# A change to a kernel

A Trainium2 kernel in raw Bass. Each change is traced through the code before it is run; then its result is given, and at the end why.

## The inputs

From the reference program:

~~~python
D_MODEL = 1024
BATCH = 1
SEQ = 128
DEPTH = 2
DEC_BATCH = 1
DEC_SEQ = 512
PAST_LEN = 128
GRID_W = 64
ROPE_THETA = 10000.0
EPS = 1e-6
Q_BLOCK = 128
N_BRANCH = 4
BRANCH_W = D_MODEL // 4
GDN_HEADS = 4
GDN_DK = BRANCH_W // GDN_HEADS
GDN_DV = BRANCH_W // GDN_HEADS
GDN_CHUNK = 64
CONV_K = 5
DIFF_HEADS = 4
DIFF_DV = BRANCH_W // DIFF_HEADS
DIFF_DQK = DIFF_DV // 2
SGU_GROUPS = 4
SGU_DIM = BRANCH_W // SGU_GROUPS
SPATIAL_CHUNK = 128
GQA_HEADS = 4
GQA_KV_HEADS = 2
GQA_DH = BRANCH_W // GQA_HEADS
N_GROUPS = 4
EXPERTS_PER_GROUP = 4
N_EXPERTS = N_GROUPS * EXPERTS_PER_GROUP
TOP_K_INNER = 2
D_EXPERT = D_MODEL // 4
IN_COLS = sum(IN_WIDTHS)
kernel_name = 'hybrid_diffusion_prefix_trunk'
~~~

The reference program's inputs, by name, type and shape:

~~~text
x_prompt: float32 [1, 128, 1024]
x_sample: float32 [1, 512, 1024]
state_gdn: float32 [1, 2, 2, 4, 64, 64]
cache_diff_k: float32 [1, 2, 128, 4, 64]
cache_diff_v: float32 [1, 2, 128, 4, 64]
cache_gqa_k: float32 [1, 2, 128, 2, 64]
cache_gqa_v: float32 [1, 2, 128, 2, 64]
c: float32 [1, 1024]
c_ctx: float32 [1024]
ada_w: float32 [2, 1024, 6144]
ada_b: float32 [2, 6144]
norm1: float32 [2, 1024]
norm2: float32 [2, 1024]
w_in: float32 [2, 1024, 6928]
gdn_conv: float32 [2, 5, 768]
gdn_a_log: float32 [2, 2, 4]
gdn_dt_bias: float32 [2, 2, 4]
gdn_norm: float32 [2, 64]
diff_lambda: float32 [2, 4, 32]
diff_norm: float32 [2, 64]
sgu_norm: float32 [2, 256]
sgu_ws: float32 [2, 4, 128, 128]
sgu_b: float32 [2, 4, 128]
gqa_qnorm: float32 [2, 64]
gqa_knorm: float32 [2, 64]
w_branch: float32 [2, 4, 256, 1024]
w_out: float32 [2, 1024, 1024]
moe_wg: float32 [2, 1024, 4]
moe_bg: float32 [2, 4]
moe_we: float32 [2, 1024, 16]
moe_be: float32 [2, 16]
moe_w1: float32 [2, 16, 1024, 256]
moe_w3: float32 [2, 16, 1024, 256]
moe_w2: float32 [2, 16, 256, 1024]
final_norm: float32 [1024]
~~~

## The kernel

This version passes the check below. Parts that the changes do not touch are left out, as marked.

~~~python
import math
from contextlib import ExitStack
import numpy as np
import concourse.bass as bass
from concourse import mybir
F32 = mybir.dt.float32
I32 = mybir.dt.int32
ALU = mybir.AluOpType
ACT = mybir.ActivationFunctionType
AX = mybir.AxisListType
P = 128
D = 1024
KD = D // P
# ... lines 14 to 16 left out
NT = T // P
EPS = 1e-6
GRID_W = 64
H = 4
DK = 64
NQKV = 6
CONV = 5
CONV_IN = CTX + LAT + 4 * (CONV // 2)
CONV_OUT = CONV_IN - 2 * (CONV // 2)
QKV_COLS = NQKV * P
TOK_COLS = 2064
GATE_COL = QKV_COLS + TOK_COLS
C_GATE, C_AB, C_QB, C_KB, C_VB, C_U, C_V, C_QD, C_KD, C_VD = 0, 256, 272, 528, 784, 1040, 1296, 1552, 1808, 1936
NE, NG, EPG, FE = 16, 4, 4, 256
HS = 64
HU = 36
MT = HU // 2
NS = 6
VISITS = HU // NS
# ... lines 36 to 42 stand in the diff
    i = np.arange(P)
    lower = (i[:, None] >= i[None, :])
    upper = (i[:, None] <= i[None, :])
    parts, at, where = [], 0, {}
    def put(name, a):
        nonlocal at
        a = np.asarray(a, np.float32).reshape(P, -1)
        where[name] = (at, a.shape[1])
        at += a.shape[1]
        parts.append(a)
    put("ident", np.eye(P))
    put("ones", np.ones((P, P)))
    put("blockones", (i[:, None] // DK) == (i[None, :] // DK))
    put("tri0", upper)
    put("tri1", lower)
    put("neg0", np.where(upper, 0, MASKED))
    put("neg1", np.where(lower, 0, MASKED))
    put("before", i[:, None] < i[None, :])
    masks = []
    for s in LEVELS:
        pair = (i[:, None] // (2 * s)) == (i[None, :] // (2 * s))
# ... lines 64 to 69 stand in the diff
        nf = d // 4
        inv = (np.float32(10000.0) ** (-np.arange(nf, dtype=np.float32) / np.float32(nf))).astype(np.float32)
        ar, ac = row[:, None] * inv[None, :], col[:, None] * inv[None, :]
        c = np.concatenate([np.cos(ar), np.cos(ar), np.cos(ac), np.cos(ac)], 1)
        s = np.concatenate([-np.sin(ar), np.sin(ar), -np.sin(ac), np.sin(ac)], 1)
        put("cos_" + name, c.reshape(NT - 1, P, d).transpose(1, 0, 2))
        put("sin_" + name, s.reshape(NT - 1, P, d).transpose(1, 0, 2))
    put("first", np.tile(4.0 - np.arange(4), (P, 1)))
    put("tile_no", np.tile(np.arange(HU), (P, 1)))
    put("steps", np.tile(HS * np.arange(MAXT), (P, 1)))
# ... lines 80 to 87 left out
MODB = XT + KD * T
PTOK = MODB + 4 * D
MERGED = PTOK
OT = PTOK + NT * D
QPRE = PTOK + NT * TOK_COLS
OALL = QPRE + NQKV * CONV_IN
RING = OALL + NT * D
# ... lines 95 to 97 left out
class Own:
    def __init__(self, eng, sem):
        self.eng, self.sem, self.n = eng, sem, {}
    def tell(self, ins, sem):
        self.n[sem.name] = self.n.get(sem.name, 0) + 1
        ins.then_inc(sem, 1)
        self.eng.wait_ge(sem, self.n[sem.name])
    def link(self, ins):
        self.tell(ins, self.sem)
    def send(self, ins, sem):
        self.n[sem.name] = self.n.get(sem.name, 0) + 1
        ins.then_inc(sem, 1)
    def settle(self, sem):
        self.eng.wait_ge(sem, self.n[sem.name])
def build(nc, a, outs, where):
    ctx = ExitStack()
    ds = bass.ds
    with ctx:
# ... lines 116 to 128 left out
        psum = ctx.enter_context(nc.psum_tensor("psum", [P, 8, 512], F32))
# ... lines 130 to 135 left out
        def c_(name):
            at, w = where[name]
            return consts[:, at:at + w]
        def ar(at, *shape):
            n = int(np.prod(shape))
            v = arena[:, at:at + n]
            if len(shape) == 2:
                v = v.rearrange("p (a b) -> p a b", b=shape[1])
            elif len(shape) == 3:
                v = v.rearrange("p (a b c) -> p a b c", b=shape[1], c=shape[2])
            return v
# ... lines 147 to 156 left out
        ident, ones = c_("ident"), c_("ones")
# ... lines 158 to 166 left out
        Q = {n: ctx.enter_context(nc.semaphore(n)) for n in "scat g0 g1 f0 f1 f2 f3 wa0 wa1 wa2 wa3 wa4 wa5 wb0 wb1 wb2 wb3 wb4 wb5".split()}
# ... lines 168 to 176 left out
        def bc(v, shape, axis):
            return v.unsqueeze(axis).broadcast_to([P, *shape])
# ... lines 179 to 182 left out
        rows = ar(PTOK + NT * D, 6, 256)
# ... lines 184 to 195 left out
        def load_ada_half(sp, S, layer, n):
# ... lines 197 to 199 left out
            src = a["ada_w"][ds(layer, 1), kh * 512:(kh + 1) * 512, i * D:(i + 1) * D]
            sp.dma_start(ada_ring[n % 3], src.rearrange("a (k p) n -> p (a k) n", p=P)).then_inc(S[f"aw{n % 3}"], 16)
# ... lines 202 to 211 left out
        def ada_row(own, S, i, where_of):
            b, c0 = where_of(i)
            add = nc.vector.tensor_tensor(rows[:, i, :], psum[:, b, c0:c0 + 256], ada_b[:, i, :], ALU.add)
# ... lines 215 to 220 left out
        def store_ada(sp, S, layer):
            sp.wait_ge(S["row_done"], 6)
            for c in range(4):
                for st in range(2):
                    sp.dma_start(mod_rows[ds(layer, 1), st, :].rearrange("a (i c j) -> c a i j", i=6, c=4)[c],
                                 rows[CT * c + st:CT * c + st + 1, :, :]).then_inc(S["stored_mod"], 16)
# ... lines 227 to 276 left out
                act.dma_start(h[:, 1:NT, :], a["x_sample"][0].rearrange("(t p) d -> p t d", p=P)).then_inc(S0["loaded"], 16)
                act.dma_start(consts[:, :], a["consts"]).then_inc(S0["loaded"], 16)
                act.dma_start(ids[:, :], a["ids"]).then_inc(S0["loaded"], 16)
                act.wait_ge(S0["loaded"], 64)
# ... lines 281 to 287 stand in the diff
                        "vss")
        M = sems("merge", "lg0 lg1 lg2 h_in wo g1 wa0 wa1 own_a own_v own_p tr_ps tr_done sig up_ps prod sum "
                          "out_ps gprod")
        R = sems("route", "modb own_a own_v std xm xt_ps xt_done w_in lg_ps e_in e_out e2_in e2_out assign "
                          "rank_ps slots stored aw0 aw1 aw2 rows_in mod_ps row_done stored_mod")
        X = sems("exp", "f1 ids_in own_v st0 st1 xt_ps xt_done h_ps sig hdn "
                        "ht_ps ht_done y_ps y_v g2 fused")
        def modulate_tiles(eng_v, own, S, tmp, A_, B_, want=None):
            for t in range(NT):
# ... lines 297 to 301 left out
                own.tell(nc.vector.tensor_tensor(tmp[:, t % 2, :], tmp[:, t % 2, :], B_[:, st, :], ALU.add), S["xm"])
        GW = 256
# ... lines 304 to 310 left out
        def load_gate_weights(sp, sem, chunk):
            at = GATE_COL + chunk * GW
# ... lines 313 to 330 left out
        def gate_filler(pe, S, bank_of):
            issued = [0]
            def fill(n):
                for _ in range(min(n, GITEMS * KD - issued[0])):
                    i, k = issued[0] // KD, issued[0] % KD
                    c, part = i // PER_CHUNK, i % PER_CHUNK
                    if k == 0:
                        if part == 0 and c >= 2:
                            pe.wait_ge(S[f"gw{c % 2}"], 16 * (c // 2))
                        before = [j for j in range(i) if bank_of(j) == bank_of(i)]
                        if before:
                            pe.wait_ge(S["gl_done"], before[-1] + 1)
                    f, half = (part // 2) * P, (part % 2) * HT
                    ins = nc.tensor.matmul(psum[:, bank_of(i), 0:HT], gw[c % 2][:, k, f:f + P],
                                           gate_xt[:, k, half:half + HT], start=(k == 0), stop=(k == KD - 1))
                    if k == KD - 1:
                        ins.then_inc(S["gl_ps"], 1)
                    issued[0] += 1
            return fill
        def gate_evacuator(act, own, S, bank_of):
            copied = [0]
            def evac(n):
                n = min(n, GITEMS)
                for i in range(copied[0], n):
                    act.wait_ge(S["gl_ps"], i + 1)
                    if i >= 3:
                        act.wait_ge(S[f"gs{i % 3}"], 16 * (i // 3))
                    own.send(nc.scalar.activation(gout[:, i % 3, :], psum[:, bank_of(i), 0:HT], ACT.Copy), S["gl_done"])
                copied[0] = max(copied[0], n)
# ... lines 360 to 371 left out
        def load_modb(sp, sem, scale, shift):
            for j, (st, at) in enumerate(((0, scale), (1, scale), (0, shift), (1, shift))):
                sp.dma_start(modb[:, j, :], row_of(l, st, at * D)).then_inc(sem, 16)
        with nc.Block() as block:
# ... lines 376 to 402 left out
            def evacuate(i, copy):
                n, kind, x0, x1, x2 = items[i]
                src = psum[:, 4 + i % 4, :]
# ... lines 406 to 411 left out
            def _(pe):
# ... lines 413 to 420 left out
                def project(i):
                    n, kind, x0, x1, x2 = items[i]
# ... lines 423 to 459 left out
            def _(v):
# ... lines 461 to 468 left out
                for i in range(1, len(items), 2):
                    v.wait_ge(N1["proj_ps"], i + 1)
                    own.send(evacuate(i, lambda o, x: nc.vector.tensor_copy(o, x)), N1["evac_v"])
        qkv = ar(MODB, NQKV, CONV_OUT)
        o_all = ar(OALL, NT, D)
        g0 = RING
        kvtok = ar(g0, NT, 512)
        dtm = ar(g0 + 2560, 2, H, P)
        mm_ = ar(g0 + 3584, 2, H, P)
# ... lines 478 to 485 stand in the diff
        S_ = ar(g0 + 11264, 4, P)
        sig = ar(TMP, 2, CONV_OUT)
        convw = ar(TMP + 1300, CONV, NQKV)
# ... lines 489 to 494 left out
        gcols = sm(300, NT, 16)
        gbk = sm(380, NT, 16)
# ... lines 497 to 501 left out
        def pos(t):
            return 0 if t == 0 else 2 * (CONV // 2) + t * P
        def tiles_of(step):
# ... lines 505 to 518 stand in the diff
                clear(sp, "norm1")
                for k in range(CONV):
                    sp.dma_start(convw[:, k, :], a["gdn_conv"][ds(l, 1), k, :].rearrange("a (c p) -> p (a c)", p=P),
                                 allow_slow_non_contiguous=True).then_inc(G["conv_in"], 16)
                for dst, src in ((dtb, a["gdn_dt_bias"][ds(l, 1)].rearrange("a d h -> (a d h)")),
                                 (alog, a["gdn_a_log"][ds(l, 1)].rearrange("a d h -> (a d h)")),
                                 (gng, a["gdn_norm"][ds(l, 1)].rearrange("a d -> (a d)"))):
                    sp.dma_start(dst, src.partition_broadcast(P)).then_inc(G["tiny_in"], 16)
                move_gates(sp, G, 0, range(16))
                sp.wait_ge(G["s_new"], 8)
                for hf in range(2):
                    for d in range(2):
                        blocks = S_[hf * DK:(hf + 1) * DK, 2 * d:2 * d + 2, hf * DK:(hf + 1) * DK]
                        sp.dma_start(outs["state"][0, ds(l, 1), d, hf::2].rearrange("a c k v -> k (a c) v"), blocks)\
                          .then_inc(G["s_out"], 16)
                sp.wait_ge(G["s_out"], 64)
                for hf in range(2):
                    for d in range(2):
                        blocks = S_[hf * DK:(hf + 1) * DK, 2 * d:2 * d + 2, hf * DK:(hf + 1) * DK]
                        sp.dma_start(blocks, a["state_gdn"][0, ds(l, 1), d, hf::2].rearrange("a c k v -> k (a c) v"))\
                          .then_inc(G["s_in"], 16)
                sp.wait_ge(G["s_in"], 64)
# ... lines 541 to 543 left out
            def _(pe):
                fill = gate_filler(pe, G, gdn_gate_bank)
# ... lines 546 to 557 left out
                for t in range(NT):
                    if t >= 2:
                        pe.wait_ge(G["tr_done"], t - 1)
                    for c in range(4):
                        ins = nc.tensor.transpose(psum[:, 4 + t % 2, c * P:(c + 1) * P],
                                                  qkv[:, 2 + c, pos(t):pos(t) + P], ident)
                    ins.then_inc(G["tr_ps"], 1)
                    if t in (1, 3):
                        fill(KD)
                pe.wait_ge(G["la"], 1)
                for t in range(NT):
                    for d in range(2):
                        nc.tensor.matmul(psum[:, 0, t * 16 + 4 * d:t * 16 + 4 * d + 4], c_(f"tri{d}"),
                                         la[:, t, 4 * d:4 * d + 4], start=True, stop=True)
                    ins = nc.tensor.matmul(psum[:, 0, t * 16 + 8:t * 16 + 16], ones, la[:, t, :], start=True, stop=True)
# ... lines 573 to 579 stand in the diff
                            o = slice(hh * P, (hh + 1) * P)
                            ins = nc.tensor.matmul(psum[:, 4 + d, o],
                                                   la[:, t, 4 * d + hh:4 * d + hh + 1].broadcast_to([P, P]),
# ... lines 583 to 590 stand in the diff
                            pe.wait_ge(G["xt_new"], 2 * nl * step)
                        for d, t in enumerate(tiles):
                            for hh in range(H):
                                base, c = (hh % 2) * DK, hh // 2
                                kt = qkv[base:base + DK, 2 + c, pos(t):pos(t) + P]
                                other = qkv[base:base + DK, col + c, pos(t):pos(t) + P]
                                ins = nc.tensor.matmul(psum[:, first + hh % 2, (2 * d + c) * P:(2 * d + c + 1) * P],
# ... lines 598 to 625 stand in the diff
                                    nc.tensor.matmul(psum[:, 2 + d, o:o + DK], Xt[:, d, hh, :],
                                                     half(T_[:, d, hh, :], s, d), start=True, stop=True)
                                o += 256
                                ins = nc.tensor.matmul(psum[:, 2 + d, o:o + DK], T_[:, d, hh, :],
                                                       half(Xt[:, d, hh, :], s, 1 - d), start=True, stop=True)
                            ins.then_inc(G["u_ps"], 1)
                        fill(FILL_U)
                    pe.wait_ge(G["zero"], 1)
                    if step == 1:
                        pe.wait_ge(G["s_in"], 64)
                    for d, t in enumerate(tiles):
                        pe.wait_ge(G["xt_new"], (step * nl + nl - 1) * 2 + d + 1)
                        for c in range(2):
                            nc.tensor.matmul(psum[:, d, c * P:(c + 1) * P], qkv[:, 2 + c, pos(t):pos(t) + P],
# ... lines 640 to 643 left out
                        ins.then_inc(G["ksqs_ps"], 1)
                    fill(FILL_S)
                    for d, t in enumerate(tiles):
                        pe.wait_ge(G["r_new"], 2 * step + d + 1)
# ... lines 648 to 650 left out
                        ins.then_inc(G["y_ps"], 1)
                    fill(FILL_Y)
                    for d, t in enumerate(tiles):
                        pe.wait_ge(G["y_done"], 2 * step + d + 1)
                        pe.wait_ge(G["kd"], 2 * step + d + 1)
                        if step < NT - 1:
                            pe.wait_ge(G["gsub"], H * (2 * step + d + 3))
# ... lines 658 to 660 left out
                        ins.then_inc(G["st_ps"], 1)
# ... lines 662 to 664 left out
                        ins.then_inc(G["my_ps"], 1)
                fill(GITEMS * KD)
            @block.scalar
            def _(act):
                own = Own(act, G["own_a"])
                evac = gate_evacuator(act, own, G, gdn_gate_bank)
# ... lines 671 to 678 left out
                for c in range(4):
# ... lines 680 to 682 left out
                    own.tell(nc.scalar.activation(sig[:, c % 2, :], qkv[:, c, :], ACT.Square), G["sq"])
# ... lines 684 to 687 left out
                    evac(9 + c)
                act.wait_ge(G["ab_abs"], 1)
                own.link(nc.scalar.activation(abe, abx, ACT.Exp))
                own.tell(nc.scalar.activation(abe, abe, ACT.Ln, bias=one_col), G["ab_exp"])
                for t in range(NT):
                    act.wait_ge(G["tr_ps"], t + 1)
                    own.tell(nc.scalar.activation(kvtok[:, t, :], psum[:, 4 + t % 2, :], ACT.Copy), G["tr_done"])
                    evac(13 + t // 2)
                act.wait_ge(G["gcols"], 1)
# ... lines 697 to 718 stand in the diff
                        own.send(nc.scalar.activation(y_[:, d, :], psum[:, 2 + d, 0:256], ACT.Copy), G["y_done"])
                    evac(FILL_PRE + FILL_STEP * (step + 1) // KD)
                evac(GITEMS)
                act.wait_ge(G["oreduced"], 1)
# ... lines 723 to 725 left out
            def _(v):
# ... lines 727 to 731 left out
                own.tell(vec.memset(o_all[:, :, 0:256], 0.0), G["zero"])
                for c in range(NQKV):
                    own.link(vec.tensor_scalar(qkv[:, c, :], qpre[:, c, 0:CONV_OUT], conv_w(c, 0), None, ALU.mult))
                    for k in range(1, CONV):
                        ins = vec.scalar_tensor_tensor(qkv[:, c, :], qpre[:, c, k:k + CONV_OUT], conv_w(c, k),
                                                       qkv[:, c, :], ALU.mult, ALU.add)
                        (own.link if k < CONV - 1 else lambda x: own.tell(x, G["conv"]))(ins)
                own.link(vec.tensor_copy(ab, ptok[:, :, C_AB:C_AB + 16]))
                own.link(vec.tensor_tensor(ab[:, :, 0:8], ab[:, :, 0:8], bc(dtb, [NT, 8], 1), ALU.add))
                own.tell(vec.scalar_tensor_tensor(abx, ab, -1.0, ab, ALU.mult, ALU.min), G["ab_abs"])
                v.wait_ge(G["sqrt"], 1)
                for c in range(4):
                    v.wait_ge(G["sqrt"], c + 1)
                    own.link(vec.reciprocal(sig[:, c % 2, :], sig[:, c % 2, :]))
                    own.tell(vec.tensor_tensor(qkv[:, c, :], qkv[:, c, :], sig[:, c % 2, :], ALU.mult), G["qkn"])
                v.wait_ge(G["ab_exp"], 1)
                own.link(vec.scalar_tensor_tensor(la, ab[:, :, 0:8], 0.0, abe[:, :, 0:8], ALU.max, ALU.add))
                own.link(vec.tensor_tensor(la, la, bc(alog, [NT, 8], 1), ALU.mult))
                own.tell(vec.tensor_scalar(la, la, -1.0, None, ALU.mult), G["la"])
                own.link(vec.scalar_tensor_tensor(abx[:, :, 8:16], ab[:, :, 8:16], 0.0, abe[:, :, 8:16],
                                                  ALU.min, ALU.subtract))
# ... lines 753 to 761 stand in the diff
                        for hh in range(H):
                            own.send(vec.scalar_tensor_tensor(
# ... lines 764 to 771 stand in the diff
                    v.wait_ge(G["kk_ps"], step + 1)
                    for d in range(2):
                        own.send(vec.tensor_tensor(heads(bt[:, d]), prod(0, d), heads(dtm[:, d]), ALU.mult), G["bt"])
# ... lines 775 to 793 stand in the diff
                                         G["x_new"])
                            x = halves(Xt[:, d], s, 1 - d)
                            own.send(vec.tensor_tensor(x, x, blocks(psum[:, 2 + d, 256:512], s), ALU.subtract),
                                     G["xt_new"])
                    hd = lambda x: x.rearrange("p (a b) -> p a b", a=H)
                    for d, t in enumerate(tiles):
                        v.wait_ge(G["ksqs_ps"], 2 * step + d + 1)
                        egb = bc(eg[:, t, 4 * d:4 * d + 4], [H, DK], 2)
                        own.link(vec.tensor_tensor(hd(r_[:, d, :]), hd(psum[:, d, 0:256]), egb, ALU.mult))
                        own.send(vec.tensor_tensor(r_[:, d, :], kvtok[:, t, 256:512], r_[:, d, :], ALU.subtract),
                                 G["r_new"])
                    for d, t in enumerate(tiles):
                        egb = bc(eg[:, t, 4 * d:4 * d + 4], [H, DK], 2)
                        own.link(vec.tensor_tensor(hd(oq[:, d, :]), hd(psum[:, d, 256:512]), egb, ALU.mult))
                    for d, t in enumerate(tiles):
                        v.wait_ge(G["st_ps"], 2 * step + d + 1)
                        if step == 1 and d == 0:
                            v.wait_ge(G["s_in"], 64)
                        for c in range(2):
                            for hf in range(2):
                                q = slice(hf * DK, (hf + 1) * DK)
                                hh = 8 + 4 * d + 2 * c + hf
# ... lines 816 to 819 left out
                    for d, t in enumerate(tiles):
                        v.wait_ge(G["my_ps"], 2 * step + d + 1)
# ... lines 822 to 825 left out
                v.wait_ge(G["osum"], 1)
                own.tell(vec.tensor_reduce(oss, otmp.rearrange("p t (h d) -> p (t h) d", h=H), AX.X, ALU.add),
                         G["oreduced"])
                v.wait_ge(G["ostd"], 1)
                own.link(vec.reciprocal(oss, oss))
                for t in range(NT):
                    own.link(vec.tensor_tensor(oA(t), oA(t), bc(oss[:, t * H:(t + 1) * H], [H, DK], 2), ALU.mult))
                    own.link(vec.tensor_tensor(oA(t), oA(t), bc(gng, [H, DK], 1), ALU.mult))
# ... lines 834 to 837 left out
            @block.gpsimd
            def _(g):
                own = Own(g, G["own_p"])
# ... lines 841 to 849 stand in the diff
                        if step:
                            g.wait_ge(G["st_ps"], 2 * (step - 1) + d + 1)
                        own.send(nc.gpsimd.tensor_tensor(
                            kd_[:, d, :].rearrange("p (a b) -> p a b", a=H),
                            kvtok[:, t, 0:256].rearrange("p (a b) -> p a b", a=H),
                            bc(ekd[:, t, 4 * d:4 * d + 4], [H, DK], 2), ALU.mult), G["kd"])
                    for s in range(nl):
                        for d in range(2):
                            if s == 0:
# ... lines 859 to 868 stand in the diff
        qk = ar(g0, 7, QK_COLS)
        vcb, vcd = ar(g0 + 5376, 256), ar(g0 + 5632, 128)
        kcb, kcd = ar(g0 + 5760, 256), ar(g0 + 6016, 128)
        E2 = [ar(g0 + 6144, 2, 640), ar(TMP, 2, 640)]
        PT = [ar(g0 + 7424, 5, P), ar(TMP + 1280, 5, P)]
        ws = ar(g0 + 8064, H, P)
        wsT = ar(g0 + 8576, H, P)
        vn = ar(g0 + 9088, NT, 256)
        qdn = ar(g0 + 10368, NT, 384)
        rt1 = ar(MODB, NT, 512)
        rt2 = ar(MODB + 2560, 512)
        cb, sb_ = (c_(f"{x}_b").rearrange("p (t d) -> p t d", d=32) for x in ("cos", "sin"))
        cd, sd = (c_(f"{x}_d").rearrange("p (t d) -> p t d", d=64) for x in ("cos", "sin"))
# ... lines 882 to 903 left out
        with nc.Block() as block:
            @block.sync
            def _(sp):
                clear(sp, "gdn")
                for dst, src in ((qg, a["gqa_qnorm"]), (kg, a["gqa_knorm"]), (dng, a["diff_norm"]), (sgn, a["sgu_norm"])):
                    sp.dma_start(dst, src[ds(l, 1)].rearrange("a d -> (a d)").partition_broadcast(P)).then_inc(B["in_b"], 16)
# ... lines 910 to 915 left out
                for dst, src in ((kcb, a["cache_diff_k"]), (vcb, a["cache_diff_v"]), (kcd, a["cache_gqa_k"]),
                                 (vcd, a["cache_gqa_v"])):
                    sp.dma_start(dst, src[0, ds(l, 1)].rearrange("a s h d -> (a s) (h d)")).then_inc(B["in_ws"], 16)
                for dst, src in ((outs["dk"], ptok[:, 0, C_KB:C_KB + 256]), (outs["dv"], ptok[:, 0, C_VB:C_VB + 256]),
                                 (outs["gv"], ptok[:, 0, C_VD:C_VD + 128])):
                    sp.dma_start(dst[0, ds(l, 1)].rearrange("a s h d -> (a s) (h d)"), src).then_inc(B["ctx_out"], 16)
# ... lines 922 to 929 left out
            def _(pe):
                tr = nc.tensor.transpose
                fill = gate_filler(pe, B, att_gate_bank)
# ... lines 933 to 966 left out
                def scores(i):
                    for n in units_of[i]:
# ... lines 969 to 971 left out
                        if j < H:
                            hh = 2 * j + u
                            chunk, kchunk, base, w = hh // 4, 4 + hh // 4, 32 * (hh % 4), 32
                        else:
                            g = j - H
                            chunk, kchunk, base, w = 2 + g % 2, 6, DK * (g // 2), DK
# ... lines 978 to 997 left out
                def values(i):
# ... lines 999 to 1001 left out
                    if i:
                        pe.wait_ge(B["o_done"], i)
# ... lines 1004 to 1027 left out
            def _(act):
                own = Own(act, B["own_a"])
                evac = gate_evacuator(act, own, B, att_gate_bank)
# ... lines 1031 to 1081 left out
            def _(v):
# ... lines 1083 to 1126 left out
                def combine(i):
# ... lines 1128 to 1130 left out
                    if i >= 2:
                        v.wait_ge(B["o_done"], i - 1)
# ... lines 1133 to 1141 left out
                def outputs(i):
                    t, j = att_items[i]
                    v.wait_ge(B["o_ps"], i + 1)
                    at = (256 + j * DK) if j < H else (768 + (j - H) * DK)
# ... lines 1146 to 1202 left out
        with nc.Block() as block:
            @block.sync
            def _(sp):
                clear(sp, "att")
                for i in range(2 * H):
# ... lines 1208 to 1214 left out
                    at = n * KD + c * 4
# ... lines 1216 to 1373 left out
                    nc.tensor.matmul(o, c_("before"), assign[:, t, :], start=(t == 0), stop=True)
# ... lines 1375 to 1509 left out
        with nc.Block() as block:
            @block.sync
            def _(sp):
# ... lines 1513 to 1519 left out
                sp.wait_ge(X["y_ps"], MT)
# ... lines 1521 to 1523 left out
            def _(g):
# ... lines 1525 to 1534 left out
                def load_down(u):
                    if u >= NS:
                        g.wait_ge(X["y_ps"], (u - NS) // 2 + 1)
# ... lines 1538 to 1571 left out
            def _(pe):
# ... lines 1573 to 1600 left out
                def down(j):
# ... lines 1602 to 1615 left out
                    ins.then_inc(X["y_ps"], 1)
# ... lines 1617 to 1627 left out
            def _(act):
                def evac_x(j):
# ... lines 1630 to 1632 left out
                    nc.scalar.activation(xgT[:, j % 2, :], bank(0, 2), ACT.Copy).then_inc(X["xt_done"], 1)
                evac_x(0)
                for j in range(MT + 1):
# ... lines 1636 to 1642 left out
                    if j < MT:
                        act.wait_ge(X["ht_ps"], j + 1)
                        if j >= 1:
                            act.wait_ge(X["y_ps"], j)
                        nc.scalar.activation(hT, psum[:, 2 + j % 2, 0:256], ACT.Copy)\
                            .then_inc(X["ht_done"], 1)
                    if j >= 1:
                        act.wait_ge(X["y_v"], j)
                        for hf in range(2):
                            at = unit_of(2 * (j - 1) + hf) * HS
                            act.dma_start(y_rows[at:at + HS, :], yv[hf * HS:(hf + 1) * HS, (j - 1) % 2, :])\
                               .then_inc(stX[(j - 1) % 2], 16)
                for t in range(NT):
                    f1 = fin[2 * (t % 4)]
                    act.wait_ge(fX[t % 4], 32 * (t // 4 + 1))
                    nc.scalar.activation(f1, f1, ACT.Copy, scale=wtop[:, t, 0:1]).then_inc(X["f1"], 1)
            @block.vector
            def _(v):
                vec = nc.vector
                def store_y(j):
                    v.wait_ge(X["y_ps"], j + 1)
# ... lines 1664 to 1687 left out
        F = sems("fin", "gain own_a own_v std done out")
# ... lines 1689 to 1691 left out
        with nc.Block() as block:
            @block.sync
            def _(sp):
                sp.dma_start(fgain, a["final_norm"].partition_broadcast(P)).then_inc(F["gain"], 16)
                for t in range(NT):
                    sp.wait_ge(F["done"], t + 1)
# ... lines 1698 to 1737 left out
~~~

## The check

Each version is built for the chip and then run in the instruction-level simulator with its race detector on. The run must end, and the outputs must be finite and agree with the reference within bounds. A version can fail by a data race, a semaphore race, a deadlock, NaN or inf, wrong values, a read of memory that it has not written, or a refusal by the build. The simulator fills memory that was never written with NaN and refuses most reads of bytes that still belong to an earlier tile.

## Change 1, to the kernel above

~~~diff
--- before.py
+++ after.py
@@ -36,7 +36,9 @@
 PASSES = NS // 2
 MAXT = T // HS
 CT = 32
-LEVELS = [1, 2, 4, 8, 16, 32, 64]
+LEVELS = [16, 32, 64]
+BW = 16
+NB = P // BW
 MASKED = -1e30
 BIG = 1e30
 def constants():
@@ -64,6 +66,7 @@
         row_hi, col_hi = (i[:, None] // s) % 2, (i[None, :] // s) % 2
         masks += [pair & (row_hi == 0) & (col_hi == 1), pair & (row_hi == 1) & (col_hi == 0)]
     put("levels", np.stack(masks, 1))
+    put("diag", (i[:, None] // BW) == (i[None, :] // BW))
     tok = np.arange(LAT)
     row, col = (tok // GRID_W).astype(np.float32), (tok % GRID_W).astype(np.float32)
     for name, d in (("b", 32), ("d", 64)):
@@ -281,7 +284,7 @@
         N1 = sems("norm1", "h_out gate_w modb w0 w1 w2 own_a own_v std xm xt_ps xt_done proj_ps evac_a evac_v")
         G = sems("gdn", "gl_ps gl_done gw0 gw1 gs0 gs1 gs2 conv_in tiny_in own_a own_v own_p conv sig silu sq ssq sqrt qkn tr_ps tr_done ab_abs "
                         "ab_exp la gcol_ps gcols gexps g_ps kk_ps kq_ps gsub dt bt mm bs t_ps t_done u_ps x_new xt_new "
-                        "ksqs_ps r_new y_ps y_done my_ps o_done kd st_ps s_new s_in s_out zero osum oreduced "
+                        "xt0 x0_ps x0 g16_ps kk16_ps kk16 e16_in e16_out d16 lb_ps x16 picks ksqs_ps r_new y_ps y_done my_ps o_done kd st_ps s_new s_in s_out zero osum oreduced "
                         "ostd osig ofin")
         B = sems("att", "gl_ps gl_done gw0 gw1 gs0 gs1 gs2 in_b in_ws own_a own_v own_p sq rstd_in rstd qd_ready roped tr_ps tr_done ctx_out sc_ps "
                         "mx e comb rl pt_ps pt_done o_ps o_done wt_ps wt_done vn z_ps z_done lam_e lam ssd sstd "
@@ -478,8 +481,16 @@
         bt = ar(g0 + 4608, 2, H, P)
         bs = ar(g0 + 5632, 2, H, P)
         X_ = ar(g0 + 6656, 2, H, P)
-        Xt = ar(g0 + 7680, 2, H, P)
+        Xts = [ar(g0 + 7680, 2, H, P), ar(QPRE, 2, H, P)]
         T_ = ar(g0 + 8704, 2, H, P)
+        NTH = NT * H
+        D16 = ar(QPRE, BW, 2, NTH)
+        kk16 = ar(QPRE + 640, BW, NTH)
+        kkt = ar(QPRE + 960, H, P)
+        X16 = [ar(QPRE + 1472 + d * 320, BW, NTH) for d in range(2)]
+        xd = ar(QPRE + 2112, BW, NTH)
+        gg = ar(QPRE + 2432, 2, 2 * NTH)
+        eye16 = ar(QPRE + 2512, BW)
         r_ = ar(g0 + 9728, 2, 256)
         y_ = ar(g0 + 10240, 2, 256)
         kd_ = ar(g0 + 10752, 2, 256)
@@ -505,14 +516,32 @@
             return (0, 0) if step == 0 else (step, NT - step)
         conv_w = lambda c, k: convw[:, k, c:c + 1]
         gdn_gate_bank = lambda i: 6 + i % 2
-        FILL_PRE, FILL_KK, FILL_T, FILL_U, FILL_S, FILL_Y = 15, 3, 2, 1, 2, 2
-        FILL_STEP = FILL_KK + FILL_T + (len(LEVELS) - 1) * (FILL_T + FILL_U) + FILL_S + FILL_Y
+        FILL_PRE, FILL_KK, FILL_X, FILL_T, FILL_U, FILL_S, FILL_Y = 18, 4, 3, 2, 2, 2, 3
+        FILL_STEP = FILL_KK + FILL_X + len(LEVELS) * (FILL_T + FILL_U) + FILL_S + FILL_Y
         def half(x, s, which):
             return x.rearrange("p (b w c) -> p b w c", w=2, c=LEVELS[s])[:, :, which, :]
         def halves(x, s, which):
             return x.rearrange("p h (b w c) -> p h b w c", w=2, c=LEVELS[s])[:, :, :, which, :]
         def blocks(x, s):
             return x.rearrange("p (h b c) -> p h b c", h=H, c=LEVELS[s])
+        nl = len(LEVELS)
+        same_block = c_("diag")
+        picks = ar(g0 + 6656, BW, P)
+        row_of_block = lambda r: picks[:, r, :]
+        lb_at, lb_last, b, at = {}, {}, 0, 0
+        for q in range(BW - 1):
+            n = (BW - 1 - q) * NTH
+            if at + n > 512:
+                b, at = b + 1, 0
+            lb_at[q], lb_last[b], at = (b, at), q, at + n
+        LBB = b + 1
+        def lb(q):
+            b, at = lb_at[q]
+            n = BW - 1 - q
+            return psum[:, b, at:at + n * NTH].rearrange("p (i b) -> p i b", b=NTH)
+        def later(d, q):
+            r = q if d == 0 else BW - 1 - q
+            return r, (slice(r + 1, BW) if d == 0 else slice(0, r))
         with nc.Block() as block:
             @block.sync
             def _(sp):
@@ -573,7 +602,6 @@
                 ins.then_inc(G["gcol_ps"], 1)
                 pe.wait_ge(G["tr_done"], NT)
                 pe.wait_ge(G["gcols"], 1)
-                nl = len(LEVELS)
                 def decay_rows(step):
                     for d, t in enumerate(tiles_of(step)):
                         for hh in range(H):
@@ -583,8 +611,38 @@
                                                    c_(f"tri{d}"), start=True, stop=True)
                         ins.then_inc(G["g_ps"], 1)
                 decay_rows(0)
+                for t in range(NT):
+                    if t >= 2:
+                        pe.wait_ge(G["kk16"], t - 1)
+                    half_ = 2 * (t % 2)
+                    for hh in range(H):
+                        base, c = (hh % 2) * DK, hh // 2
+                        kt = qkv[base:base + DK, 2 + c, pos(t):pos(t) + P]
+                        ins = nc.tensor.matmul(psum[:, half_ + hh % 2, c * P:(c + 1) * P],
+                                               kt, kt, start=True, stop=True)
+                    ins.then_inc(G["kk16_ps"], 1)
+                pe.wait_ge(G["picks"], 1)
+                pe.wait_ge(G["gsub"], 2 * H)
+                for r in range(BW):
+                    ins = nc.tensor.matmul(psum[:, 4 + r // 12, (r % 12) * 2 * NTH:(r % 12 + 1) * 2 * NTH],
+                                           row_of_block(r), gg[:, 0, :], start=True, stop=True)
+                ins.then_inc(G["g16_ps"], 1)
+                fill(2 * KD)
+                pe.wait_ge(G["d16"], 1)
+                for d in range(2):
+                    for q in range(BW - 1):
+                        if d and lb_at[q][1] == 0:
+                            pe.wait_ge(G["x16"], lb_last[lb_at[q][0]] + 1)
+                        r, rows = later(d, q)
+                        ins = nc.tensor.matmul(lb(q), row_of_block(r), D16[:, rows, d, :], start=True, stop=True)
+                        if q == lb_last[lb_at[q][0]]:
+                            ins.then_inc(G["lb_ps"], 1)
+                    if d == 0:
+                        fill(KD)
+                pe.wait_ge(G["x16"], 2 * (BW - 1))
                 for step in range(NT):
                     tiles = tiles_of(step)
+                    Xt = Xts[step % 2]
                     for S_free, first, col in (("s_new", 0, 2), ("o_done", 2, 0)):
                         if step:
                             pe.wait_ge(G[S_free], (8 if first == 0 else 2) * step)
@@ -598,28 +656,33 @@
                                                        kt, other, start=True, stop=True)
                         ins.then_inc(G["kk_ps"] if first == 0 else G["kq_ps"], 1)
                     fill(FILL_KK)
+                    pe.wait_ge(G["bt"], 2 * step + 2)
+                    for d in range(2):
+                        pe.wait_ge(G["xt0"], 2 * step + d + 1)
+                        for hh in range(H):
+                            ins = nc.tensor.transpose(psum[:, d, hh * P:(hh + 1) * P], Xt[:, d, hh, :], ident)
+                        ins.then_inc(G["x0_ps"], 1)
+                    fill(FILL_X)
                     for s in range(nl):
                         for d in range(2):
-                            n = (step * nl + s) * 2 + d
-                            pe.wait_ge(G["bs"], n + 1)
+                            pe.wait_ge(G["bs"], (step * nl + s) * 2 + d + 1)
                             if s == 0:
-                                pe.wait_ge(G["bt"], 2 * step + 2)
-                            if s:
+                                pe.wait_ge(G["x0"], 2 * step + d + 1)
+                            else:
                                 pe.wait_ge(G["x_new"], (step * (nl - 1) + s - 1) * 2 + d + 1)
                             for hh in range(H):
-                                rhs = ident if s == 0 else X_[:, d, hh, :]
-                                ins = nc.tensor.matmul(psum[:, d, hh * P:(hh + 1) * P], bs[:, d, hh, :], rhs,
-                                                       start=True, stop=True)
+                                ins = nc.tensor.matmul(psum[:, d, hh * P:(hh + 1) * P], bs[:, d, hh, :],
+                                                       X_[:, d, hh, :], start=True, stop=True)
                             ins.then_inc(G["t_ps"], 1)
-                        if s == 2 and step < NT - 1:
+                        if s == 0 and step < NT - 1:
                             decay_rows(step + 1)
                         fill(FILL_T)
                         if s == 0:
                             pe.wait_ge(G["mm"], 2 * step + 2)
-                            continue
                         for d in range(2):
-                            pe.wait_ge(G["xt_new"], (step * nl + s - 1) * 2 + d + 1)
-                            pe.wait_ge(G["t_done"], (step * (nl - 1) + s - 1) * 2 + d + 1)
+                            if s:
+                                pe.wait_ge(G["xt_new"], (step * nl + s - 1) * 2 + d + 1)
+                            pe.wait_ge(G["t_done"], (step * nl + s) * 2 + d + 1)
                             for hh in range(H):
                                 o = hh * DK
                                 if s < nl - 1:
@@ -697,22 +760,36 @@
                 own.link(nc.scalar.activation(eg, gcols[:, :, 0:8], ACT.Exp))
                 own.link(nc.scalar.activation(ekd[:, :, 0:8], gbk[:, :, 8:16], ACT.Exp))
                 own.tell(nc.scalar.activation(ekd[:, :, 8:16], gcols[:, :, 8:16], ACT.Exp), G["gexps"])
-                nl = len(LEVELS)
                 def decays(step):
                     for d in range(2):
                         act.wait_ge(G["gsub"], H * (2 * step + d + 1))
                         own.send(nc.scalar.activation(dtm[:, d], dtm[:, d], ACT.Exp), G["dt"])
                 decays(0)
+                act.wait_ge(G["e16_in"], 1)
+                own.send(nc.scalar.activation(D16.rearrange("p i d b -> p (i d b)"), D16.rearrange("p i d b -> p (i d b)"),
+                                              ACT.Exp), G["e16_out"])
+                act.wait_ge(G["lb_ps"], 1)
+                evac(17)
+                act.wait_ge(G["lb_ps"], LBB + 1)
+                evac(18)
                 for step in range(NT):
-                    for s in range(1, nl):
+                    done = FILL_PRE * KD + FILL_STEP * step + FILL_KK
+                    for d in range(2):
+                        act.wait_ge(G["x0_ps"], 2 * step + d + 1)
+                        own.send(nc.scalar.activation(X_[:, d].rearrange("p a b -> p (a b)"), psum[:, d, :],
+                                                      ACT.Copy), G["x0"])
+                    evac(done // KD)
+                    done += FILL_X
+                    for s in range(nl):
                         for d in range(2):
                             act.wait_ge(G["t_ps"], (step * nl + s) * 2 + d + 1)
-                            if s >= 2:
-                                act.wait_ge(G["u_ps"], (step * (nl - 1) + s - 2) * 2 + d + 1)
+                            if s >= 1:
+                                act.wait_ge(G["u_ps"], (step * nl + s - 1) * 2 + d + 1)
                             own.send(nc.scalar.activation(T_[:, d].rearrange("p a b -> p (a b)"), psum[:, d, :],
                                                           ACT.Copy), G["t_done"])
-                        evac(FILL_PRE + (FILL_STEP * step + FILL_KK + FILL_T + s * (FILL_T + FILL_U)) // KD)
-                        if s == 4 and step < NT - 1:
+                        evac(done // KD)
+                        done += FILL_T + FILL_U
+                        if s == 1 and step < NT - 1:
                             decays(step + 1)
                     for d in range(2):
                         act.wait_ge(G["y_ps"], 2 * step + d + 1)
@@ -753,9 +830,11 @@
                 v.wait_ge(G["gcol_ps"], 1)
                 own.link(vec.tensor_copy(gcols, psum[:, 0, 0:NT * 16].rearrange("p (t x) -> p t x", t=NT)))
                 own.link(vec.tensor_tensor(gbk[:, :, 0:8], gcols[:, :, 0:8], abx[:, :, 8:16], ALU.subtract))
+                for n, src in ((0, gcols), (1, gbk)):
+                    own.link(vec.tensor_copy(gg[:, n, :].rearrange("p (d t h) -> p d t h", d=2, t=NT),
+                                             src[:, :, 0:8].rearrange("p t (d h) -> p d t h", d=2)))
                 own.tell(vec.tensor_tensor(gbk[:, :, 8:16], gcols[:, :, 8:16], gbk[:, :, 0:8], ALU.subtract), G["gcols"])
                 v.wait_ge(G["gexps"], 1)
-                nl = len(LEVELS)
                 def decay_exponents(step):
                     for d, t in enumerate(tiles_of(step)):
                         v.wait_ge(G["g_ps"], 2 * step + d + 1)
@@ -764,8 +843,38 @@
                                 dtm[:, d, hh, :], psum[:, 4 + d, hh * P:(hh + 1) * P],
                                 gbk[:, t, 4 * d + hh:4 * d + hh + 1], c_(f"neg{d}"), ALU.subtract, ALU.add), G["gsub"])
                 decay_exponents(0)
+                for t in range(NT):
+                    v.wait_ge(G["kk16_ps"], t + 1)
+                    pair = psum[:, 2 * (t % 2):2 * (t % 2) + 2, 0:2 * P].rearrange("p r (c i) -> p r c i", c=2)
+                    own.tell(vec.tensor_tensor(kkt.rearrange("p (c r) i -> p r c i", r=2), pair,
+                                               same_block.unsqueeze(1).unsqueeze(1).broadcast_to([P, 2, 2, P]), ALU.mult),
+                             G["kk16"])
+                    own.link(vec.tensor_reduce(kk16[:, :, t * H:(t + 1) * H].rearrange("p i h -> p h i"),
+                                               kkt.rearrange("p h (b i) -> p h i b", b=NB), AX.X, ALU.add))
+                v.wait_ge(G["g16_ps"], 1)
+                flat = lambda r0, r1: D16[:, r0:r1].rearrange("p i d b -> p i (d b)")
+                own.link(vec.tensor_tensor(flat(0, 12), psum[:, 4, 0:24 * NTH].rearrange("p (i b) -> p i b", i=12),
+                                           bc(gg[:, 1, :], [12, 2 * NTH], 1), ALU.subtract))
+                own.tell(vec.tensor_tensor(flat(12, 16), psum[:, 5, 0:8 * NTH].rearrange("p (i b) -> p i b", i=4),
+                                           bc(gg[:, 1, :], [4, 2 * NTH], 1), ALU.subtract), G["e16_in"])
+                own.link(vec.tensor_reduce(eye16, ident.rearrange("p (b i) -> p i b", b=NB), AX.X, ALU.add))
+                for d in range(2):
+                    own.link(vec.tensor_copy(X16[d], bc(eye16, [BW, NTH], 2)))
+                v.wait_ge(G["e16_out"], 1)
+                for d in range(2):
+                    ins = vec.scalar_tensor_tensor(D16[:, :, d, :], D16[:, :, d, :], 1.0, kk16, ALU.min, ALU.mult)
+                    own.link(ins) if d == 0 else own.tell(ins, G["d16"])
+                for d in range(2):
+                    for q in range(BW - 1):
+                        r, rows = later(d, q)
+                        n = BW - 1 - q
+                        v.wait_ge(G["lb_ps"], LBB * d + lb_at[q][0] + 1)
+                        own.link(vec.tensor_tensor(xd[:, 0:n, :], lb(q), bc(X16[d][:, r, :], [n, NTH], 1), ALU.mult))
+                        own.tell(vec.tensor_tensor(X16[d][:, rows, :], X16[d][:, rows, :], xd[:, 0:n, :], ALU.subtract),
+                                 G["x16"])
                 for step in range(NT):
                     tiles = tiles_of(step)
+                    Xt = Xts[step % 2]
                     heads = lambda x: x.rearrange("p (c r) i -> p r c i", r=2)
                     prod = lambda b, d: psum[:, b:b + 2, 2 * d * P:2 * (d + 1) * P].rearrange("p r (c i) -> p r c i", c=2)
                     v.wait_ge(G["dt"], 2 * step + 2)
@@ -775,19 +884,14 @@
                     v.wait_ge(G["kq_ps"], step + 1)
                     for d in range(2):
                         own.send(vec.tensor_tensor(heads(mm_[:, d]), prod(2, d), heads(dtm[:, d]), ALU.mult), G["mm"])
-                    idb = bc(ident, [H, P], 1)
                     for s in range(nl):
-                        if s == 3 and step < NT - 1:
+                        if s == 1 and step < NT - 1:
                             own.settle(G["mm"])
                             decay_exponents(step + 1)
                         for d in range(2):
+                            v.wait_ge(G["u_ps"], (step * nl + s) * 2 + d + 1)
                             if s == 0:
-                                v.wait_ge(G["t_ps"], (step * nl) * 2 + d + 1)
-                                own.send(vec.tensor_tensor(X_[:, d], idb, psum[:, d, :].rearrange(
-                                    "p (a b) -> p a b", a=H), ALU.subtract), G["x_new"])
-                                own.send(vec.tensor_tensor(Xt[:, d], idb, bs[:, d], ALU.subtract), G["xt_new"])
-                                continue
-                            v.wait_ge(G["u_ps"], (step * (nl - 1) + s - 1) * 2 + d + 1)
+                                v.wait_ge(G["xt0"], 2 * step + d + 1)
                             if s < nl - 1:
                                 x = halves(X_[:, d], s, d)
                                 own.send(vec.tensor_tensor(x, x, blocks(psum[:, 2 + d, 0:256], s), ALU.subtract),
@@ -841,9 +945,21 @@
                 for c in range(NQKV):
                     g.wait_ge(G["sig"], c + 1)
                     own.tell(nc.gpsimd.tensor_tensor(qkv[:, c, :], qkv[:, c, :], sig[:, c % 2, :], ALU.mult), G["silu"])
-                nl = len(LEVELS)
+                own.send(nc.gpsimd.tensor_copy(picks.rearrange("p r (b c) -> p r b c", b=NB),
+                                               ident.rearrange("p (b r) -> p r b", b=NB).unsqueeze(3)
+                                                   .broadcast_to([P, BW, NB, BW])), G["picks"])
                 g.wait_ge(G["tr_done"], NT)
                 g.wait_ge(G["gexps"], 1)
+                def spread(step):
+                    for d, t in enumerate(tiles_of(step)):
+                        own.send(nc.gpsimd.tensor_tensor(
+                            Xts[step % 2][:, d].rearrange("p h (b i) -> p h b i", b=NB),
+                            X16[d][:, :, t * H:(t + 1) * H].rearrange("p i h -> p h i").unsqueeze(2)
+                                .broadcast_to([P, H, NB, BW]),
+                            same_block.rearrange("p (b i) -> p b i", b=NB).unsqueeze(1).broadcast_to([P, H, NB, BW]),
+                            ALU.mult), G["xt0"])
+                g.wait_ge(G["x16"], 2 * (BW - 1))
+                spread(0)
                 for step in range(NT):
                     tiles = tiles_of(step)
                     for d, t in enumerate(tiles):
@@ -859,10 +975,12 @@
                                 g.wait_ge(G["bt"], 2 * step + d + 1)
                             else:
                                 g.wait_ge(G["t_ps"], (step * nl + s - 1) * 2 + d + 1)
-                                if s == 1:
-                                    g.wait_ge(G["xt_new"], (step * nl) * 2 + d + 1)
                             own.send(nc.gpsimd.tensor_tensor(bs[:, d], bt[:, d], bc(levels[:, s, d, :], [H, P], 1),
                                                              ALU.mult), G["bs"])
+                    if step < NT - 1:
+                        if step >= 1:
+                            g.wait_ge(G["y_ps"], 2 * step)
+                        spread(step + 1)
                 g.wait_ge(G["o_done"], 2 * NT)
                 own.tell(nc.gpsimd.tensor_tensor(otmp, o_all[:, :, 0:256], o_all[:, :, 0:256], ALU.mult), G["osum"])
         QK_COLS = T + P
~~~

### Trace

1. The diff in order.
- `LEVELS` becomes [16, 32, 64]; `BW` = 16, `NB` = 8; constant "diag".
- Twelve new semaphores in G.
- `Xts` = two buffers (g0+7680, QPRE). At QPRE: `D16`, `kk16`, `kkt`, `X16`, `xd`, `gg`, `eye16`. `picks` at g0+6656.
- New FILL constants; `lb` layout in PSUM banks 0-5.
- PE: kk16, g16 and lb matmuls, then `Xt` transposes into bank d, renumbered waits.
- ScalarE: `D16` exp, `x0` copy, evac schedule. VectorE: 16-wide substitution, first-level branch removed. GpSimd: `picks`, `spread`, `xt_new` wait removed.

2. Space. NT = 5, so NTH = 20. From QPRE: `D16` 0-640, `kk16` 640-960, `kkt` 960-1472, `X16` 1472-2112, `xd` 2112-2432, `gg` 2432-2512, `eye16` 2512-2528. The qpre area holds 6·648 = 3888. Is qpre still live at the first write, `gg`? VectorE is its printed reader in the conv, and each op there is followed by `own.link` or `own.tell` before `gg`. Closed. `levels` shrinks by 1024 columns and diag adds 128.

3. Aliases. `Xts[1]` covers QPRE 0-1024, over `D16`, `kk16` and part of `kkt`. Its first writer is `spread(1)`, behind GpSimd's `g.wait_ge(G["x16"], 2 * (BW - 1))` = 30. The 30th update needs the last lb matmul, so `D16` has been read. `picks` (6656-8704) covers `X_` and `Xts[0]`; `spread(0)` has the same wait, and `X_` is written after `x0_ps`. The Trainium skill says matmuls complete in program order, which carries earlier PE reads with a later increment. Closed.

4. Values. `picks[k,r,m]` is 1 where k = 16·block(m)+r, so a matmul broadcasts row r of each block. g16 gives g_i; subtracting `gg[:,1]` (g_j − log β_j) and taking exp matches `dtm`. Entries on the wrong side may become huge, even inf, but `ALU.min` with 1.0 precedes the product; valid entries do not exceed 1. `kkt` uses head = 2c + r, as `heads` does. `X16[p,i]` starts as p%16 == i and updates X[i,p] −= B[i,r]·X[r,p]: forward substitution, stored as Xt. For d=1, r = 15−q and rows 0..r−1 give n = r = 15−q. Agreed.

5. The lb layout. Sizes are 300, 280, 260, 240, 220, 200, 180, ... Bank 0: q0; 1: q1; 2: q2-3 (500); 3: q4-5 (420); 4: q6-8 (480); 5: q9-14 (420). LBB = 6. PE increments `lb_ps` once per bank; VectorE waits 6d + bank + 1. For d=1, bank 2 waits `x16` ≥ 4, after q3 was read. No overwrite and no collision. g16 fills 480 columns of bank 4 and 160 of bank 5.

6. Are banks free in the prelude? g16 waits `gsub` 8, so decay reads of 4-5 are over. kk16 pairs alternate 0-1 and 2-3; t=2 waits `kk16` 1, told after the PSUM read. Head row tiles 0 and 64 use different banks. lb waits `d16`, which follows all those VectorE reads. Step 0's kk waits `x16` 30. Closed.

7. Operands. `kk16` products take one PSUM and one SBUF input; GpSimd touches only SBUF; new patterns have at most three free dims. `D16`, `picks` and `X16` are fully written before reading. `kkt` is rewritten only after the linked reduce.

8. Main loop counts, nl = 3. Step 0: `bt` 2, `xt0` 1 and 2, transposes, `x0` 1 and 2, then t. At s=1 PE wants `x_new` 1 for d=0, sent at s=0; step 4, s=2, d=1 wants (8+1)·2+2 = 20, the total sent. `t_done`, `u_ps` and `xt_new` number (step·3+s)·2+d+1, 30 in all. The last r path wants `xt_new` (12+2)·2+2 = 30. Agreed.

9. Reuse. Bank d is rewritten by t at s=0 after ScalarE's `x0`, later after `t_done`. Bank 2+d is written at s=0 after `mm`, later after `xt_new`. Does `T_` at s=0 lack a wait on the previous step's u matmuls? `t_ps` of the new step comes from later PE matmuls, so they are complete. `X_` by `x0` follows PE's earlier `x_new` waits likewise.

10. `spread(step+1)` writes the buffer used in step−1, and `g.wait_ge(G["y_ps"], 2 * step)` says that step's y matmuls are done. At step 2 it waits 4, exactly steps 0-1. VectorE waits `xt0` before updating. Without the `xt_new` wait, `bs` had only one extra reader, the removed VectorE subtraction; `t_ps` guards PE's.

11. Decay move. PE writes banks 4-5 at s=0, after `o_done` and `s_new`; VectorE takes them at s=1 after settling `mm`; ScalarE exponentiates after its s=1 copy has signalled `t_done`. No cycle.

12. Filler. The prelude adds 2+1 items: 15 to 18. A step is 4+3+3·4+2+3 = 24 matmuls, 3 items. Item 17 needs `gl_done` 16, supplied by `evac(17)` after `lb_ps` 1, which PE increments before that fill. In step 0 item 20 starts at count 160, in the T fill of s=2, and needs 19 evacuations: ScalarE does `evac(19)` at s=1 (155//8 = 19). Issued in time.

13. SP stores items 0-15, then waits `s_new` 8. Item 18 needs `gs0` 96, satisfied by item 15. Item 19 needs item 16 stored, hence `s_new` 8; it is evacuated only in `evac(21)` after both `y_done`, and `s_new` then needs nothing further from ScalarE. No cycle. Item 20 is chunk 5 and waits for its weights within step 0. Its load is in left-out `move_gates` lines; chunk 3 ends at item 15, inside the first range, but the exact place is not printed.

14. Semaphores: G has 69 names.

15. Forecast: no fault follows from the printed lines. The riskiest new access is `spread` writing the aliased `Xts` buffers, closed by `x16` ≥ 30 and by `y_ps` ≥ 2·step. The remaining doubt is the weight load for item 20 and other left-out lines. The version should pass.

Verdict before the run: it passes the check (chance of passing: 80 in 100).

### Result

The version produced NaN or inf.

~~~text
NonfiniteError: dt.float32@arena_set+19536:[[43264, 128], [1, 640]]_acted has 927 nonfinite elements, 1.131591796875%
~~~

## Trying a fix

Step 4 foresaw inf but trusted a later clamp. The message names a ScalarE output of 640 columns at arena offset 19536. That is `D16`: 16·2·20 columns at QPRE = 5120 + 4096 + 5·2064, with `XT` likely at 0. Of 128·640 elements, 927 are nonfinite. VectorE forms g_i − g_j + log β_j for both sides of every 16-token block and tells `e16_in`. Valid entries are not positive, but reversed pairs can pass fp32 exp's overflow point, near 88.7. `dtm` avoids this by adding `neg0` or `neg1` first. The added `D16` Exp has no such bound, and `ALU.min` with 1.0 runs only after `e16_out`, when the inf is already written. The exponents must be bounded before `e16_in`; one min with 0.0 there covers both directions and preserves valid entries.

~~~diff
--- before.py
+++ after.py
@@ -856,6 +856,8 @@
                 own.link(vec.tensor_tensor(flat(0, 12), psum[:, 4, 0:24 * NTH].rearrange("p (i b) -> p i b", i=12),
                                            bc(gg[:, 1, :], [12, 2 * NTH], 1), ALU.subtract))
-                own.tell(vec.tensor_tensor(flat(12, 16), psum[:, 5, 0:8 * NTH].rearrange("p (i b) -> p i b", i=4),
-                                           bc(gg[:, 1, :], [4, 2 * NTH], 1), ALU.subtract), G["e16_in"])
+                own.link(vec.tensor_tensor(flat(12, 16), psum[:, 5, 0:8 * NTH].rearrange("p (i b) -> p i b", i=4),
+                                           bc(gg[:, 1, :], [4, 2 * NTH], 1), ALU.subtract))
+                d16_flat = D16.rearrange("p i d b -> p (i d b)")
+                own.tell(vec.tensor_scalar(d16_flat, d16_flat, 0.0, None, ALU.min), G["e16_in"])
                 own.link(vec.tensor_reduce(eye16, ident.rearrange("p (b i) -> p i b", b=NB), AX.X, ALU.add))
                 for d in range(2):
~~~

Every exponent reaching the `D16` Exp is now at most 0, so no result can overflow, while the entries that the substitution uses keep their values. Both subtractions are linked before the in-place min, and `e16_in` is still told once, so its wait of 1 holds. No space or semaphore is added. The remaining risk is a later fault that the early stop hid, in the substitution, the `spread` aliases or the weight load for item 20. Chance of passing: 83 in 100.

The patched version passed the check.

The run confirms that bounding the `D16` exponents before `e16_in` is enough to pass; the patched version was not run on a chip. The patch removes the inf that the check refused, and all of the 16-wide substitution stays. The later `ALU.min` with 1.0 already turned that inf into 1.0, so by the code the products get the same values as before: the patch quiets the check and does not change the result. It costs one more linked VectorE instruction before the exp and leaves the later `ALU.min` with 1.0 nearly idle. `XT` at 0 was a guess, marked as likely. The code shows no other unbounded exp in the change.

## Why change 1 failed

The check fails a version for NaN or inf, and the run shows that this reaches an intermediate that a later instruction would clamp. Before the change, the mask constants added before the exp kept these decays finite.

On a chip the old order looks harmless: the old clamp would turn inf into 1.0 before any product. That follows from the code and is not run.

The trace in hindsight. Step 4 went wrong. It wrote that wrong-side entries "may become huge, even inf, but `ALU.min` with 1.0 precedes the product". It assumed that only a non-finite value reaching the product or an output counts. The check lists NaN or inf as a failure of its own beside wrong values.

The retained decay path, which masks before its exp, showed the contrast. The actual gate values are not printed, so the code alone shows only that nothing bounded the exponents; that some overflowed is known from the run.

Step 15 repeated the error by naming the aliased `Xts` writes as the riskiest access and leaving the exp out. The recounts hold: bank fills 300, 280, 500, 420, 480 and 420, LBB = 6, item 20 at matmul 160, and 69 names in G. The patched version keeps all of them and passed, so the doubt about the weight load for item 20 did not come true. The trace saw the inf but did not count it as a fault.

To carry over. When a change computes exp of decay differences for a whole block and discards one side later, check that the mask or clamp comes before the exp, because this simulator rejects an inf at the exp that writes it.
